# A change to a kernel

A Trainium2 kernel in Tile. Each change is traced through the code before it is run; then its result is given, and at the end why.

## The inputs

From the reference program:

~~~python
D_MODEL = 1024
BATCH = 1
SEQ = 1024
DEPTH = 1
CHUNK = 64
Q_BLOCK = 128
SB_HEADS = 8
SB_HEAD_DIM = 64
SB_WIDTH = SB_HEADS * SB_HEAD_DIM
GLA_HEADS = 4
GLA_KEY_WIDTH = D_MODEL // 2
GLA_VALUE_WIDTH = D_MODEL
GLA_DK = GLA_KEY_WIDTH // GLA_HEADS
GLA_DV = GLA_VALUE_WIDTH // GLA_HEADS
GLA_GATE_RANK = 16
GLA_GATE_TAU = 16.0
D_FF = 4 * D_MODEL
EPS = 1e-6
SPLIT_SIZES = (SB_WIDTH, SB_WIDTH, SB_WIDTH,
               GLA_KEY_WIDTH, GLA_KEY_WIDTH, GLA_VALUE_WIDTH, GLA_VALUE_WIDTH, GLA_GATE_RANK,
               D_MODEL, D_MODEL)
D_IN = 3 * SB_WIDTH + 2 * GLA_KEY_WIDTH + 2 * GLA_VALUE_WIDTH + GLA_GATE_RANK + 2 * D_MODEL
kernel_name = 'hybrid_stickbreak_gla_sqrelu_block'
_drawn_inputs = setup_inputs
def setup_inputs(seed: int = 0) -> dict:
    key = jax.random.key(seed)
    ks = jax.random.split(key, 16)
    f32 = jnp.float32
    def w(k, shape, fan_in):
        return jax.random.normal(k, shape, f32) * (fan_in ** -0.5)
    def gain(k, shape):
        return 1.0 + 0.02 * jax.random.normal(k, shape, f32)
    return {
        'x': jax.random.normal(ks[0], (BATCH, SEQ, D_MODEL), f32),
        'norm_mix': gain(ks[1], (DEPTH, D_MODEL)),
        'w_in': w(ks[2], (DEPTH, D_MODEL, D_IN), D_MODEL),
        'w_gate_up': w(ks[3], (DEPTH, GLA_GATE_RANK, GLA_KEY_WIDTH), GLA_GATE_RANK),
        'b_gate_up': 0.1 * jax.random.normal(ks[4], (DEPTH, GLA_KEY_WIDTH), f32),
        'gla_norm': gain(ks[5], (DEPTH, GLA_DV)),
        'w_proj_sb': w(ks[6], (DEPTH, SB_WIDTH, D_MODEL), SB_WIDTH),
        'w_proj_gla': w(ks[7], (DEPTH, GLA_VALUE_WIDTH, D_MODEL), GLA_VALUE_WIDTH),
        'w_out': w(ks[8], (DEPTH, D_MODEL, D_MODEL), D_MODEL),
        'norm_mlp': gain(ks[9], (DEPTH, D_MODEL)),
        'w_ff1': w(ks[10], (DEPTH, D_MODEL, D_FF), D_MODEL),
        'w_ff2': w(ks[11], (DEPTH, D_FF, D_MODEL), D_FF),
        'norm_final': gain(ks[12], (D_MODEL,)),
    }
def setup_inputs(seed=0):
    import zlib
    import numpy as np
    out = dict(_drawn_inputs(seed))
    spreads = {}
    factors = {'norm_mix': 3.29,
     'b_gate_up': 3.939,
     'gla_norm': 8.0,
     'norm_mlp': 10.855,
     'norm_final': 8.254}
    for name, (base, spread) in spreads.items():
        noise = np.random.default_rng([zlib.crc32(name.encode()), seed]).standard_normal(out[name].shape)
        drawn = base * np.exp(spread * noise) if base else spread * noise
        out[name] = __import__('jax').numpy.asarray(drawn.astype(out[name].dtype))
    for name, factor in factors.items():
        out[name] = (out[name] * factor).astype(out[name].dtype)
    return out
~~~

## The kernel

This version passes the check below. Parts that the changes do not touch are left out, as marked.

~~~python
from contextlib import ExitStack
import concourse.bass as bass
import concourse.tile as tile
from concourse import mybir
from concourse.masks import make_identity
from concourse._compat import with_exitstack
F32 = mybir.dt.float32
F32R = mybir.dt.float32r
I32 = mybir.dt.int32
AF = mybir.ActivationFunctionType
ALU = mybir.AluOpType
PSUM = bass.MemoryType.PSUM
DRAM = bass.MemoryType.DRAM
P = 128
T = 1024
D = 1024
NT = T // P
KT = D // P
HALF = 512
FF = 4096
NF = FF // P
EPS = 1e-6
SB_PAIRS = 4
SB_D = 64
G_HEADS = 4
DV = 256
RANK = 16
TAU = 16.0
LEVELS = (64, 32, 16, 8, 4, 2)
GLA_FILL = (1, 1, 0, 1, 1, 0, 1, 3)
VG_AHEAD = 1
VG_START = 2
MASK_AFTER = 4
WG_AFTER = 2
SB_GATES = (3, 2, 3)
SB_FILL = ((0, 1, 3, 2, 1, 2, 0, 1), (0, 1, 3, 1, 1, 1, 1, 1), (0, 1, 2, 2, 1, 2, 1, 1), (0, 2, 2, 2, 3, 1, 1, 1))
SBQ, SBK, SBV = 0, 512, 1024
GQ, GK, GV, GO, GL = 1536, 2048, 2560, 3584, 4608
GATE_A, GATE_B = 4624, 5648
@with_exitstack
def hybrid_block_kernel(ctx, tc, x, norm_mix, w_in, w_gate_up, b_gate_up, gla_norm, w_proj_sb, w_proj_gla,
# ... lines 42 to 45 left out
    w_out, w_ff1, w_ff2 = w_out[0], w_ff1[0], w_ff2[0]
    const = ctx.enter_context(tc.tile_pool(name="const", bufs=1))
    wp = ctx.enter_context(tc.tile_pool(name="wp", bufs=2))
    dram = ctx.enter_context(tc.tile_pool(name="dram", bufs=1, space=DRAM))
    small = ctx.enter_context(tc.tile_pool(name="small", bufs=4))
    nc.scalar.preload_act_table_set("natural_log_exp_and_others")
    ident = const.tile([P, P], F32, name="ident")
    make_identity(nc, ident)
    mhalf = const.tile([P, 1], F32, name="mhalf")
    nc.vector.memset(mhalf, -0.5)
    one = const.tile([P, 1], F32, name="one")
    nc.vector.memset(one, 1.0)
    mix_b = dram.tile([KT, P, T], F32, name="mix_b")
    gate_a = dram.tile([KT, P, T], F32, name="gate_a")
    gate_b = dram.tile([KT, P, T], F32, name="gate_b")
    o_gla = dram.tile([KT, P, T], F32, name="o_gla")
    def split_sb(hi, lo, src, hi_eng, lo_eng=nc.vector):
        if hi_eng is nc.scalar:
            nc.scalar.copy(out=hi, in_=src)
        else:
            hi_eng.tensor_copy(out=hi, in_=src)
        lo_eng.tensor_tensor(out=lo, in0=src, in1=hi.bitcast(F32), op=ALU.subtract)
    def load_w(shape, pieces, pool=None, tag="w", lo_eng=nc.vector, bufs=2):
        pool = pool or wp
        raw = wp.tile(shape, F32, tag="raw", name="raw", bufs=2)
        for dst, src in pieces(raw):
            nc.sync.dma_start(out=dst, in_=src)
        hi = pool.tile(shape, F32R, tag=tag + "hi", name="whi", bufs=bufs)
        lo = pool.tile(shape, F32R, tag=tag + "lo", name="wlo", bufs=bufs)
        split_sb(hi, lo, raw, nc.scalar, lo_eng)
        return hi, lo
    def load_cols(w, c0, nk=KT):
        return load_w([P, nk, P], lambda r: [(r, w[:, c0:c0 + P].rearrange("(k p) c -> p k c", p=P))])
    def load_nat(w, c0, pool=None, tag="w", lo_eng=nc.vector):
        return [load_w([P, 4, DV], lambda r: [(r, w[kh * 512:(kh + 1) * 512, c0:c0 + DV].rearrange("(k p) c -> p k c", p=P))],
                       pool=pool, tag=tag, lo_eng=lo_eng)
                for kh in range(2)]
    rstd_ins = []
    def rstd_of(ss, n):
        ms = small.tile([P, 1], F32, tag="ms", name="ms")
        if n == 1:
            nc.vector.tensor_scalar(out=ms, in0=ss, scalar1=EPS, scalar2=None, op0=ALU.add)
        else:
            nc.vector.scalar_tensor_tensor(out=ms, in0=ss[:, 0:1], scalar=EPS, in1=ss[:, 1:2], op0=ALU.add, op1=ALU.add)
        r = small.tile([P, 1], F32, tag="rstd", name="rstd")
        rstd_ins.append(nc.gpsimd.tensor_tensor(out=r, in0=ms, in1=mhalf, op=ALU.pow).ins)
        return r
    def square_sum(out, in_, ss, n):
        return nc.scalar.activation(out=out, in_=in_, func=AF.Square, scale=float(n) ** -0.5, accum_out=ss).ins
    def mm3(ps, sh, sl, mh, ml, first, last):
        nc.tensor.matmul(ps, lhsT=sh, rhs=mh, start=first, stop=False)
        nc.tensor.matmul(ps, lhsT=sh, rhs=ml, start=False, stop=False)
        nc.tensor.matmul(ps, lhsT=sl, rhs=mh, start=False, stop=last)
    big = ctx.enter_context(tc.tile_pool(name="big", bufs=1))
    def big_tiles(shape, name):
        return [tuple(big.tile(shape, F32R, tag=f"big_{t}{i}", name=f"{name}_{t}{i}") for t in ("hi", "lo")) for i in range(2)]
    ht = big_tiles([P, KT, HALF], "ht")
    ps_fill = ctx.enter_context(tc.tile_pool(name="ps_fill", bufs=2, space=PSUM))
    ps_stack = ExitStack()
    ps = ps_stack.enter_context(tc.tile_pool(name="ps", bufs=1, space=PSUM))
    def bank(shape, tag, bufs=1, name="bank"):
        return ps.tile(shape, F32, tag=tag, name=name, bufs=bufs)
    def transpose_hl(src, dst, tags, bufs=1):
        for kg in range(2):
            pt = (ps_fill if tags[kg] == "fill" else ps).tile([P, 4, P], F32, tag=tags[kg], name="pt", bufs=bufs)
            for j in range(4):
                nc.tensor.transpose(pt[:, j, :], src[kg][:, j * P:(j + 1) * P], ident)
            hi, lo = dst(kg)
            nc.scalar.copy(out=hi, in_=pt)
            nc.vector.tensor_tensor(out=lo, in0=pt, in1=hi.bitcast(F32), op=ALU.subtract)
    def proj_t(w, half):
        whi, wlo = w
        acc = ps_fill.tile([P, HALF], F32, tag="fill", name="mmt")
        hh, hl = ht[half]
        for k in range(KT):
            mm3(acc, whi[:, k, :], wlo[:, k, :], hh[:, k, :], hl[:, k, :], k == 0, k == KT - 1)
        return acc
    def proj_n(w, tt, n, ring="mm"):
        if ring == "fill":
            acc = ps_fill.tile([P, n], F32, tag="fill", name="mmn")
        else:
            acc = bank([P, n], "mm", 2, "mmn")
        sl = slice(tt % 4 * P, (tt % 4 + 1) * P)
        hh, hl = ht[tt // 4]
        per = KT // len(w)
        for k in range(KT):
            whi, wlo = w[k // per]
            mm3(acc, hh[:, k, sl], hl[:, k, sl], whi[:, k % per, :], wlo[:, k % per, :], k == 0, k == KT - 1)
        return acc
    stage = ctx.enter_context(tc.tile_pool(name="stage", bufs=2))
    fillers = []
    def fill(n=1):
        for _ in range(min(n, len(fillers))):
            fillers.pop(0)()
    def queue_unit(load, halves):
        w = []
        def half_unit(i):
            if not w:
                w.append(load())
            halves(w[0], i)
        for i in range(2):
            fillers.append(lambda i=i: half_unit(i))
    def queue_gate(c0, dst):
        def halves(w, half):
            acc = proj_t(w, half)
            raw = stage.tile([P, HALF], F32, tag="gate", name="gate", bufs=2)
            nc.scalar.copy(out=raw, in_=acc)
            nc.sync.dma_start(out=dst[:, half * HALF:(half + 1) * HALF], in_=raw)
        queue_unit(lambda: load_cols(w_in, c0), halves)
    gates = [(GATE_B + ct * P, gate_b[ct]) for ct in range(KT)] + [(GATE_A + ct * P, gate_a[ct]) for ct in range(KT)]
    gla_stack = ExitStack()
    gc = gla_stack.enter_context(tc.tile_pool(name="gc", bufs=1))
    gw = gla_stack.enter_context(tc.tile_pool(name="gw", bufs=1))
    NLEV = 7
    glow = gc.tile([96, T], F32R, name="glow")
# ... lines 161 to 164 left out
    def load_x(tt):
        halves = []
        for j in range(2):
            xt = gw.tile([P, HALF], F32, tag="lev", name="xt", bufs=NLEV)
            nc.sync.dma_start(out=xt, in_=x[tt * P:(tt + 1) * P, j * HALF:(j + 1) * HALF])
            halves.append(xt)
        x_tiles.append(halves)
    def norm_in(tt):
        halves = x_tiles[tt]
        ss = small.tile([P, 2], F32, tag="ss2", name="ss2")
        for j in range(2):
            junk = gw.tile([P, HALF], F32, tag="tmp", name="junk", bufs=2)
# ... lines 177 to 182 left out
        sl = slice(tt % 4 * P, (tt % 4 + 1) * P)
        hh, hl = ht[tt // 4]
        transpose_hl(halves, lambda kg: (hh[:, kg * 4:kg * 4 + 4, sl], hl[:, kg * 4:kg * 4 + 4, sl]),
                     (("sc", "tr"), ("st", "o"))[tt % 2])
    def load_vo(h, j, lo_eng=nc.vector):
        def pieces(r):
            rows = slice(2 * j * P, 2 * (j + 1) * P)
            return [(r[:, :, i * DV:(i + 1) * DV], w_in[rows, c0 + h * DV:c0 + (h + 1) * DV].rearrange("(k p) c -> p k c", p=P))
                    for i, c0 in enumerate((GV, GO))]
        return load_w([P, 2, 2 * DV], pieces, pool=gw, tag="wvo", lo_eng=lo_eng, bufs=4)
    load_x(0)
    for j in range(2):
        g = gw.tile([P, HALF], F32, tag="cs", name="g_mix", bufs=2)
# ... lines 196 to 201 left out
    for tt in range(1, NT):
# ... lines 203 to 205 left out
        if tt in (1, 2):
            vo.append(load_vo(0, tt + 1, nc.gpsimd))
    with tc.issue_after(norm_ins["act"][WG_AFTER]):
        bias_g = gc.tile([P, G_HEADS], F32, name="bias_g")
        nc.scalar.dma_start(out=bias_g, in_=b_gate_up[0].rearrange("(h p) -> p h", p=P))
        gain = gc.tile([P, 2], F32, name="gain")
        nc.scalar.dma_start(out=gain, in_=gla_norm[0].rearrange("(j p) -> p j", p=P))
        wg_raw = gw.tile([96, 512], F32, tag="lev", name="wg_raw", bufs=NLEV)
# ... lines 214 to 216 left out
    with tc.issue_after(norm_ins["dve"][WG_AFTER]):
        wg = gc.tile([96, 512], F32R, name="wg")
# ... lines 219 to 221 left out
    with tc.issue_after(rstd_ins[MASK_AFTER]):
        for H in (32, 16, 8, 4, 2, 1):
            nb = 64 // H
            mf = gw.tile([P, nb, H], F32, tag="on", name="mf", bufs=2)
# ... lines 226 to 230 left out
            mi = gc.tile([P, nb, H], I32, name=f"mask{H}")
            nc.vector.tensor_copy(out=mi, in_=mf)
            masks[H] = mi
        ones = gc.tile([P, P], F32R, name="ones")
        nc.gpsimd.memset(ones.bitcast(F32), 1.0)
    keep = gc.tile([P, 4, P], F32, name="keep")
    nc.gpsimd.memset(keep, 1.0)
    nc.gpsimd.memset(keep[:, :, 0:1], 0.0)
    wl_raw = gw.tile([P, KT, RANK], F32, tag="on", name="wl_raw", bufs=2)
    nc.scalar.dma_start(out=wl_raw, in_=w_in[:, GL:GL + RANK].rearrange("(k p) c -> p k c", p=P))
    wl = gw.tile([P, KT, 48], F32R, tag="lev", name="wl", bufs=NLEV)
    nc.gpsimd.memset(wl.bitcast(F32), 0.0)
    split_sb(wl[:, :, 0:RANK], wl[:, :, 32:48], wl_raw, nc.vector)
    def queue_gla_qk(h):
        res = [[None, None], [None, None]]
        def q_half(w, half):
            q1 = gw.tile([P, 4, 192], F32, tag="q1", name="q1", bufs=2)
            acc = proj_t(w, half)
            nc.scalar.mul(out=q1[:, :, 64:192], in_=acc.rearrange("p (c t) -> p c t", t=P), mul=float(P) ** -0.5)
            res[half][0] = q1
        def k_half(w, half):
            kT = gw.tile([P, 4, P], F32, tag="kT", name="kT", bufs=2)
            acc = proj_t(w, half)
            nc.scalar.copy(out=flat(kT), in_=acc)
            res[half][1] = kT
# ... lines 256 to 260 left out
    def flat(ap):
        return ap.rearrange("p c t -> p (c t)")
    def gla_pre(h, half, q1, kT):
        qv = q1[:, :, 64:192]
        cs = gw.tile([P, 4, P], F32, tag="cs", name="cs", bufs=2)
# ... lines 266 to 268 left out
        ab = gw.tile([P, HALF], F32, tag="tmp", name="ab", bufs=2)
# ... lines 270 to 272 left out
        la = gw.tile([P, HALF], F32, tag="la", name="la", bufs=1)
# ... lines 274 to 276 left out
        def fac(out, in_):
            nc.scalar.activation(out=out, in_=in_, func=AF.Exp, scale=1.0 / TAU)
# ... lines 279 to 283 left out
        e0 = gw.tile([P, 4, P], F32, tag="tmp", name="e0", bufs=2)
        fac(e0, cs)
        dec = gw.tile([P, 4], F32, tag="dec", name="dec", bufs=2)
        nc.vector.tensor_copy(out=dec, in_=e0[:, :, P - 1])
        nc.vector.tensor_tensor(out=e0, in0=e0, in1=qv, op=ALU.mult)
        qh_hi = gw.tile([P, 4, P], F32R, tag="qhh", name="qh_hi", bufs=1)
        qh_lo = gw.tile([P, 4, P], F32R, tag="qhl", name="qh_lo", bufs=1)
        split_sb(qh_hi, qh_lo, e0, nc.scalar)
        kh = gw.tile([P, 4, P], F32, tag="tmp", name="kh", bufs=2)
# ... lines 293 to 295 left out
        kt_hi = gw.tile([P, 4, P], F32R, tag="kth", name="kt_hi", bufs=1)
        kt_lo = gw.tile([P, 4, P], F32R, tag="ktl", name="kt_lo", bufs=1)
        pt = bank([P, 4, P], "tr", 1, "ptk")
        for j in range(4):
            nc.tensor.transpose(pt[:, j, :], kh[:, j, :], ident)
        nc.scalar.copy(out=kt_hi, in_=pt)
        nc.vector.tensor_tensor(out=kt_lo, in0=pt, in1=kt_hi.bitcast(F32), op=ALU.subtract)
        lev = {}
        for H in LEVELS:
            L = gw.tile([P, 4, P], F32, tag="lev", name=f"lev{H}", bufs=NLEV)
            def blk(ap):
                return ap.rearrange("p c (b two i) -> p c b two i", two=2, i=H)
            def side(ap, r):
                return blk(ap)[:, :, :, r, :]
            def merged(ap, r):
                return flat(ap).rearrange("p (b two i) -> p b two i", two=2, i=H)[:, :, r, :]
# ... lines 312 to 319 left out
        near_hi = gw.tile([P, 4, 192], F32R, tag="nrh", name="near_hi", bufs=1)
        near_lo = gw.tile([P, 4, 192], F32R, tag="nrl", name="near_lo", bufs=1)
# ... lines 322 to 324 left out
    def gla_vg(c, w):
        both = proj_n(w, c, 2 * DV)
        acc, psg = both[:, 0:DV], both[:, DV:2 * DV]
        v_hi = gw.tile([P, DV], F32R, tag="vhi", name="v_hi", bufs=3)
        v_lo = gw.tile([P, DV], F32R, tag="vlo", name="v_lo", bufs=3)
        nc.scalar.copy(out=v_hi, in_=acc)
        nc.vector.tensor_tensor(out=v_lo, in0=acc, in1=v_hi.bitcast(F32), op=ALU.subtract)
        sg = gw.tile([P, DV], F32, tag="silu", name="sg", bufs=3)
# ... lines 333 to 339 left out
    def gla_core(h, c, pre, vg):
# ... lines 341 to 353 left out
        sT = gw.tile([P, P], F32, tag="sT", name="sT", bufs=2)
        nc.vector.tensor_tensor(out=sT, in0=sc[:, 384:512], in1=ident, op=ALU.mult)
        nc.scalar.copy(out=sT[0:64, 64:128], in_=p64)
# ... lines 357 to 360 left out
        s_hi = gw.tile([P, P], F32R, tag="shi", name="s_hi", bufs=2)
        s_lo = gw.tile([P, P], F32R, tag="slo", name="s_lo", bufs=2)
# ... lines 363 to 368 left out
        if c < NT - 1:
            mm3(pk, kt_hi[:, j, :], kt_lo[:, j, :], v_hi, v_lo, True, True)
            sn = gw.tile([P, DV], F32, tag="state", name="sn", bufs=2)
# ... lines 372 to 376 left out
            n_hi = gw.tile([P, DV], F32R, tag="sthi", name="n_hi", bufs=2)
            n_lo = gw.tile([P, DV], F32R, tag="stlo", name="n_lo", bufs=2)
            split_sb(n_hi, n_lo, sn, nc.scalar)
            carry["state"] = (sn, n_hi, n_lo)
        on = gw.tile([P, DV], F32, tag="on", name="on", bufs=2)
        ss = small.tile([P, 1], F32, tag="ss", name="ss")
# ... lines 383 to 387 left out
        pt = carry["pt"]
        for d in range(2):
            nc.tensor.transpose(pt[:, d, c % 2, :], on[:, d * P:(d + 1) * P], ident)
        if c % 2 == 1:
            ot = gw.tile([P, 2, 256], F32, tag="ot", name="ot", bufs=2)
# ... lines 393 to 400 left out
    for half in range(2):
        sl = slice(half * HALF, (half + 1) * HALF)
        acc = bank([P, HALF], "mm", 2, "pgl")
# ... lines 404 to 406 left out
        gl = gw.tile([P, HALF], F32, tag="la", name="gl", bufs=1)
        nc.scalar.copy(out=gl[0:RANK, :], in_=acc[32:48, :])
        nc.vector.tensor_tensor(out=gl[0:RANK, :], in0=acc[0:RANK, :], in1=gl[0:RANK, :], op=ALU.add)
        nc.scalar.copy(out=glow[0:RANK, sl], in_=gl[0:RANK, :])
        nc.scalar.copy(out=glow[32:32 + RANK, sl], in_=gl[0:RANK, :])
# ... lines 412 to 442 left out
    xlow = ctx.enter_context(tc.tile_pool(name="xlow", bufs=1))
    o_sb = [xlow.tile([P, T], F32, tag=f"x{p}", name=f"o_sb{p}") for p in range(SB_PAIRS)]
    sb_stack = ExitStack()
    sp = sb_stack.enter_context(tc.tile_pool(name="sp", bufs=1))
    ps = sb_stack.enter_context(tc.tile_pool(name="ps_sb", bufs=1, space=PSUM))
    rows = (slice(0, 64), slice(64, 128))
    def queue_sb_values(g, res):
        w = []
        def value(tt):
            if not w:
                w.append(load_nat(w_in, SBV + g * DV))
            acc = proj_n(w[0], tt, DV, "fill")
            v2 = sp.tile([P, 4, 2, SB_D], F32R, tag="v2", name="v2", bufs=10)
            src = acc.rearrange("p (h d) -> p h d", d=SB_D)
            nc.scalar.copy(out=v2[:, :, 0, :], in_=src)
            nc.vector.tensor_tensor(out=v2[:, :, 1, :], in0=src, in1=v2[:, :, 0, :].bitcast(F32), op=ALU.subtract)
            res.insert(0, v2)
        return [lambda tt=tt: (value(tt + 1), value(tt)) for tt in range(NT - 2, -1, -2)]
    def queue_sb_qk(p):
        qs, ks, kl = [], [], []
        def q_half(w, half):
            if not qs:
                qs.extend(sp.tile([P, T], F32R, tag=f"qs{e}", name="qs", bufs=2) for e in range(2))
            sl = slice(half * HALF, (half + 1) * HALF)
            acc = proj_t(w, half)
            for e in range(2):
                me, other = rows[e], rows[1 - e]
                nc.scalar.copy(out=qs[e][me, sl], in_=acc[me, :])
                nc.vector.tensor_tensor(out=qs[e][other, sl], in0=acc[me, :], in1=qs[e][me, sl].bitcast(F32),
                                        op=ALU.subtract)
        def k_half(w, half):
            if not ks:
                ks.extend(sp.tile([P, T], F32R, tag=f"ks{e}", name="ks", bufs=2) for e in range(2))
                kl.extend(sp.tile([P, T], F32R, tag=f"kl{e}", name="kl", bufs=2) for e in range(2))
# ... lines 477 to 489 left out
    def sb_step(p, tp, e, qk, vs):
# ... lines 491 to 494 left out
        for i in range(2):
# ... lines 496 to 498 left out
            beta = sp.tile([P, width], F32, tag=f"beta{i}", name="beta", bufs=2)
            fail = sp.tile([P, width], F32, tag=f"fail{i}", name="fail", bufs=1)
# ... lines 501 to 518 left out
        for j0 in range(0, nblk, 2):
            pt = bank([P, 2, 2, P], "tr", 2, "ptw")
            w_hi = sp.tile([P, 2, 2, P], F32R, tag="w_hi", name="w_hi", bufs=2)
            w_lo = sp.tile([P, 2, 2, P], F32R, tag="w_lo", name="w_lo", bufs=2)
# ... lines 523 to 541 left out
        me, other = rows[e], rows[1 - e]
        nc.scalar.copy(out=oraw[me, :], in_=po[other, :])
        nc.vector.tensor_tensor(out=oraw[me, :], in0=po[me, :], in1=oraw[me, :], op=ALU.add)
    def sb_core(p, qk, vs, n_must):
        steps = [(tp, e) for tp in reversed(range(NT // 2)) for e in range(2)]
        given = 0
        for (tp, e), n in zip(steps, SB_FILL[p]):
            sb_step(p, tp, e, qk, vs)
            fill(n)
            given += n
        fill(n_must - given)
# ... lines 553 to 556 left out
    left = gates[n_gate:]
    for p in range(SB_PAIRS - 1):
        tail = fillers[:]
# ... lines 560 to 574 left out
    def load_b(half):
        bt.append(tuple(big.tile([P, KT, HALF], F32R, tag=f"big_{t}{half}", name=f"bt_{t}{half}") for t in ("hi", "lo")))
        for k in range(0, KT, 2):
            raw = wp.tile([P, 2, HALF], F32, tag="raw", name="raw", bufs=2)
            nc.sync.dma_start(out=raw, in_=o_gla[k:k + 2, :, half * HALF:(half + 1) * HALF].rearrange("k p t -> p k t"))
            split_sb(bt[half][0][:, k:k + 2, :], bt[half][1][:, k:k + 2, :], raw, nc.scalar)
    def queue_b(ct):
        def halves(w, half):
# ... lines 583 to 585 left out
            sg = stage.tile([P, HALF], F32, tag="gate", name="sg", bufs=2)
            nc.sync.dma_start(out=sg, in_=gate_b[ct][:, sl])
            nc.scalar.activation(out=sg, in_=sg, func=AF.Sigmoid)
            acc = ps_fill.tile([P, HALF], F32, tag="fill", name="pb")
# ... lines 590 to 603 left out
    ps = ctx.enter_context(tc.tile_pool(name="ps2", bufs=1, space=PSUM))
    xp = ctx.enter_context(tc.tile_pool(name="xp", bufs=1))
    wo_stack = ExitStack()
    wo_pool = wo_stack.enter_context(tc.tile_pool(name="wo_pool", bufs=1))
    wo = []
    def load_wo(pool, k):
        raw = wp.tile([P, D], F32, tag="raw", name="raw", bufs=2)
        load = nc.sync.dma_start(out=raw, in_=w_out[k * P:(k + 1) * P, :]).ins
        hi, lo = (pool.tile([P, D], F32R, name=f"wo_{t}{k}") for t in ("hi", "lo"))
        split_sb(hi, lo, raw, nc.scalar)
        wo.append((hi, lo))
        return load
    mixt = big_tiles([P, 4, KT, P], "mixt")
    with tc.tile_pool(name="ap", bufs=1) as ap:
        oa_hi = ap.tile([P, SB_PAIRS, T], F32R, name="oa_hi")
        oa_lo = ap.tile([P, SB_PAIRS, T], F32R, name="oa_lo")
# ... lines 620 to 624 left out
        for ct in range(KT):
# ... lines 626 to 628 left out
            for half in range(2):
                sl = slice(half * HALF, (half + 1) * HALF)
                ma = ap.tile([P, HALF], F32, tag="ma", name="ma", bufs=3)
                mb = ap.tile([P, HALF], F32, tag="mb", name="mb", bufs=3)
# ... lines 633 to 643 left out
    x2 = [xlow.tile([P, D], F32, tag=f"x{tt}", name=f"x2_{tt}") for tt in range(4)]
    x2 += [xp.tile([P, D], F32, name=f"x2_{tt}") for tt in range(4, NT)]
    col_halves = (slice(0, HALF), slice(HALF, D))
    def add_half(tt, ch, acc, dst, sums):
        sl = col_halves[ch]
        nc.vector.tensor_tensor(out=x2[tt][:, sl], in0=acc, in1=x2[tt][:, sl], op=ALU.add)
        if sums is not None:
            square_sum(dst, x2[tt][:, sl], sums[:, ch:ch + 1], D)
    with tc.tile_pool(name="op", bufs=1) as op_:
        for k in range(4, KT):
            last_load = load_wo(op_, k)
        g_row = xp.tile([P, D], F32, tag="grow", name="g_mlp", bufs=1)
        with tc.issue_after(last_load):
            for tt in range(NT):
                nc.sync.dma_start(out=x2[tt], in_=x[tt * P:(tt + 1) * P, :])
            nc.sync.dma_start(out=g_row, in_=norm_mlp[0].partition_broadcast(P))
        hns = []
        for t2 in range(NT // 2):
            accs = []
            todo = [(tt, ch) for tt in (2 * t2, 2 * t2 + 1) for ch in range(2)]
            for tt, ch in todo:
                accs.append(bank([P, HALF], "mm", 4, "pw"))
            order = [(k, i) for k in range(KT) for i in range(4)] if t2 == 0 else [(k, i) for i in range(4) for k in range(KT)]
            for k, i in order:
                tt, ch = todo[i]
                mh, ml = mixt[tt // 4]
                sl = slice(ch * HALF, (ch + 1) * HALF)
                mm3(accs[i], mh[:, tt % 4, k, :], ml[:, tt % 4, k, :], wo[k][0][:, sl], wo[k][1][:, sl], k == 0, k == KT - 1)
            for tt in (2 * t2, 2 * t2 + 1):
                hn = op_.tile([P, D], F32, tag="hn", name="hn", bufs=3)
                sums = small.tile([P, 2], F32, tag="ss2", name="sums")
                for ch in range(2):
                    add_half(tt, ch, accs[(tt % 2) * 2 + ch], hn[:, col_halves[ch]], sums)
                r = rstd_of(sums, 2)
                for sl in col_halves:
                    nc.vector.scalar_tensor_tensor(out=hn[:, sl], in0=x2[tt][:, sl], scalar=r, in1=g_row[:, sl],
                                                   op0=ALU.mult, op1=ALU.mult)
                hns.append(hn)
            if t2 == 1:
                h2t = big_tiles([P, 4, KT, P], "h2t")
            for tt in {0: (), 1: (0, 1, 2, 3), 2: (4, 5), 3: (6, 7)}[t2]:
                hh, hl = h2t[tt // 4]
                transpose_hl((hns[tt][:, :HALF], hns[tt][:, HALF:]), lambda kg: (hh[:, tt % 4, kg * 4:kg * 4 + 4, :], hl[:, tt % 4, kg * 4:kg * 4 + 4, :]),
                             ("tr", "fill"), 2)
    wo_stack.close()
    g_fin = xp.tile([P, D], F32, tag="grow", name="g_fin", bufs=1)
    nc.sync.dma_start(out=g_fin, in_=norm_final.partition_broadcast(P))
    GRP = 2
    with tc.tile_pool(name="fp", bufs=1) as fp:
        for g in range(NF // GRP):
            hid, w2 = [], []
            for u in range(GRP):
                f = g * GRP + u
                whi, wlo = load_cols(w_ff1, f * P)
                hh_, hl_ = (fp.tile([P, T], F32R, tag=t, name=t, bufs=3) for t in ("hd_hi", "hd_lo"))
                for half in range(2):
                    sl = slice(half * HALF, (half + 1) * HALF)
                    acc = bank([P, HALF], "mm", 4, "p1")
                    th, tl = h2t[half]
                    for k in range(KT):
                        mm3(acc, whi[:, k, :], wlo[:, k, :], th[:, :, k, :], tl[:, :, k, :], k == 0, k == KT - 1)
                    rl = fp.tile([P, HALF], F32, tag="rl", name="rl", bufs=2)
                    nc.scalar.activation(out=rl, in_=acc, func=AF.Relu)
                    nc.vector.scalar_tensor_tensor(out=rl, in0=acc, scalar=0.0, in1=rl, op0=ALU.max, op1=ALU.mult)
                    split_sb(hh_[:, sl], hl_[:, sl], rl, nc.scalar)
                hid.append((hh_, hl_))
                raw = wp.tile([P, D], F32, tag="raw", name="raw", bufs=2)
                nc.sync.dma_start(out=raw, in_=w_ff2[f * P:(f + 1) * P, :])
                hi = fp.tile([P, D], F32R, tag="w2hi", name="w2hi", bufs=3)
                lo = fp.tile([P, D], F32R, tag="w2lo", name="w2lo", bufs=3)
                split_sb(hi, lo, raw, nc.scalar)
                w2.append((hi, lo))
            final = g == NF // GRP - 1
            for tt in range(NT):
                tsl = slice(tt * P, (tt + 1) * P)
                fin = sums = None
                if final:
                    fin = wp.tile([P, D], F32, tag=("raw", "whi", "wlo")[tt % 3], name="fin", bufs=2)
                    sums = small.tile([P, 2], F32, tag="ss2", name="sums")
                for ch, sl in enumerate(col_halves):
                    acc = bank([P, HALF], "mm", 4, "p2")
                    for u in range(GRP):
                        mm3(acc, hid[u][0][:, tsl], hid[u][1][:, tsl], w2[u][0][:, sl], w2[u][1][:, sl],
                            u == 0, u == GRP - 1)
                    add_half(tt, ch, acc, acc, sums)
                    if final:
                        eng = nc.gpsimd if ch == 0 and tt < NT - 1 else nc.vector
                        eng.tensor_tensor(out=fin[:, sl], in0=x2[tt][:, sl], in1=g_fin[:, sl], op=ALU.mult)
                if final:
                    r = rstd_of(sums, 2)
                    c0, c1 = col_halves
                    nc.scalar.mul(out=fin[:, c0], in_=fin[:, c0], mul=r)
                    nc.sync.dma_start(out=out[tsl, c0], in_=fin[:, c0])
                    nc.vector.tensor_scalar(out=fin[:, c1], in0=fin[:, c1], scalar1=r, scalar2=None, op0=ALU.mult)
                    nc.scalar.dma_start(out=out[tsl, c1], in_=fin[:, c1])
_INS = ['x', 'norm_mix', 'w_in', 'w_gate_up', 'b_gate_up', 'gla_norm', 'w_proj_sb', 'w_proj_gla', 'w_out',
        'norm_mlp', 'w_ff1', 'w_ff2', 'norm_final']
_OUTS = [((1, 1024, 1024), 'float32')]
def kernel(**inputs):
# ... lines 743 to 749 left out
    for name in _INS:
        a = _np.ascontiguousarray(inputs[name])
        arrays[f"in_{name}_dram"] = a
        args.append(nc.dram_tensor(f"in_{name}_dram", a.shape, _mybir.dt.from_np(a.dtype), kind="ExternalInput").ap())
    for i, (shape, dtype) in enumerate(_OUTS):
        dt = _mybir.dt.from_np(_np.dtype(dtype))
        args.append(nc.dram_tensor(f"out_{i}_dram", shape, dt, kind="ExternalOutput").ap())
# ... lines 757 to 761 left out
~~~

## The check

Each version is built for the chip and then run in the instruction-level simulator with its race detector on. The run must end, and the outputs must be finite and agree with the reference within bounds. A version can fail by a data race, a semaphore race, a deadlock, NaN or inf, wrong values, a read of memory that it has not written, or a refusal by the build. The simulator fills memory that was never written with NaN and refuses most reads of bytes that still belong to an earlier tile. Tile gives a tile its slot at its first write; tiles of one tag take their slots in the order in which the code first writes them, while other ready work may be reordered; a deadlock over slots is found when the kernel is built.

## Change 1, to the kernel above

~~~diff
--- before.py
+++ after.py
@@ -59,6 +59,7 @@
     gate_a = dram.tile([KT, P, T], F32, name="gate_a")
     gate_b = dram.tile([KT, P, T], F32, name="gate_b")
     o_gla = dram.tile([KT, P, T], F32, name="o_gla")
+    x2_d = [dram.tile([P, D], F32, name=f"x2_d{tt}") for tt in range(NT)]
     def split_sb(hi, lo, src, hi_eng, lo_eng=nc.vector):
         if hi_eng is nc.scalar:
             nc.scalar.copy(out=hi, in_=src)
@@ -440,7 +441,8 @@
     fill(len(fillers))
     gla_stack.close()
     ps_stack.close()
-    xlow = ctx.enter_context(tc.tile_pool(name="xlow", bufs=1))
+    low_stack = ExitStack()
+    xlow = low_stack.enter_context(tc.tile_pool(name="xlow", bufs=1))
     o_sb = [xlow.tile([P, T], F32, tag=f"x{p}", name=f"o_sb{p}") for p in range(SB_PAIRS)]
     sb_stack = ExitStack()
     sp = sb_stack.enter_context(tc.tile_pool(name="sp", bufs=1))
@@ -602,9 +604,8 @@
     sb_core(SB_PAIRS - 1, qk, vals[1], 0)
     sb_stack.close()
     ps = ctx.enter_context(tc.tile_pool(name="ps2", bufs=1, space=PSUM))
-    xp = ctx.enter_context(tc.tile_pool(name="xp", bufs=1))
     wo_stack = ExitStack()
-    wo_pool = wo_stack.enter_context(tc.tile_pool(name="wo_pool", bufs=1))
+    wo_pool = wo_stack.enter_context(tc.tile_pool(name="wo_pool", bufs=1, side="right"))
     wo = []
     def load_wo(pool, k):
         raw = wp.tile([P, D], F32, tag="raw", name="raw", bufs=2)
@@ -641,101 +642,317 @@
                 hi, lo = (m[:, :, ct, :] for m in mixt[half])
                 m3 = ma.rearrange("p (a t) -> p a t", t=P)
                 split_sb(hi, lo, m3, nc.scalar)
-    x2 = [xlow.tile([P, D], F32, tag=f"x{tt}", name=f"x2_{tt}") for tt in range(4)]
-    x2 += [xp.tile([P, D], F32, name=f"x2_{tt}") for tt in range(4, NT)]
+    x2 = []
     col_halves = (slice(0, HALF), slice(HALF, D))
-    def add_half(tt, ch, acc, dst, sums):
-        sl = col_halves[ch]
-        nc.vector.tensor_tensor(out=x2[tt][:, sl], in0=acc, in1=x2[tt][:, sl], op=ALU.add)
-        if sums is not None:
-            square_sum(dst, x2[tt][:, sl], sums[:, ch:ch + 1], D)
-    with tc.tile_pool(name="op", bufs=1) as op_:
-        for k in range(4, KT):
-            last_load = load_wo(op_, k)
-        g_row = xp.tile([P, D], F32, tag="grow", name="g_mlp", bufs=1)
-        with tc.issue_after(last_load):
-            for tt in range(NT):
-                nc.sync.dma_start(out=x2[tt], in_=x[tt * P:(tt + 1) * P, :])
-            nc.sync.dma_start(out=g_row, in_=norm_mlp[0].partition_broadcast(P))
-        hns = []
-        for t2 in range(NT // 2):
-            accs = []
-            todo = [(tt, ch) for tt in (2 * t2, 2 * t2 + 1) for ch in range(2)]
-            for tt, ch in todo:
-                accs.append(bank([P, HALF], "mm", 4, "pw"))
-            order = [(k, i) for k in range(KT) for i in range(4)] if t2 == 0 else [(k, i) for i in range(4) for k in range(KT)]
-            for k, i in order:
-                tt, ch = todo[i]
-                mh, ml = mixt[tt // 4]
-                sl = slice(ch * HALF, (ch + 1) * HALF)
-                mm3(accs[i], mh[:, tt % 4, k, :], ml[:, tt % 4, k, :], wo[k][0][:, sl], wo[k][1][:, sl], k == 0, k == KT - 1)
-            for tt in (2 * t2, 2 * t2 + 1):
-                hn = op_.tile([P, D], F32, tag="hn", name="hn", bufs=3)
-                sums = small.tile([P, 2], F32, tag="ss2", name="sums")
-                for ch in range(2):
-                    add_half(tt, ch, accs[(tt % 2) * 2 + ch], hn[:, col_halves[ch]], sums)
-                r = rstd_of(sums, 2)
-                for sl in col_halves:
-                    nc.vector.scalar_tensor_tensor(out=hn[:, sl], in0=x2[tt][:, sl], scalar=r, in1=g_row[:, sl],
-                                                   op0=ALU.mult, op1=ALU.mult)
-                hns.append(hn)
-            if t2 == 1:
-                h2t = big_tiles([P, 4, KT, P], "h2t")
-            for tt in {0: (), 1: (0, 1, 2, 3), 2: (4, 5), 3: (6, 7)}[t2]:
-                hh, hl = h2t[tt // 4]
-                transpose_hl((hns[tt][:, :HALF], hns[tt][:, HALF:]), lambda kg: (hh[:, tt % 4, kg * 4:kg * 4 + 4, :], hl[:, tt % 4, kg * 4:kg * 4 + 4, :]),
-                             ("tr", "fill"), 2)
+    c_lo, c_hi = col_halves
+    def load_x2(tt):
+        x2.append(xlow.tile([P, D], F32, tag=f"x{tt % 4}", name=f"x2_{tt}"))
+        return nc.sync.dma_start(out=x2[tt], in_=x[tt * P:(tt + 1) * P, :])
+    def load_g(src):
+        g = []
+        for sl in col_halves:
+            g.append(stage.tile([P, HALF], F32, tag="gate", name="g_row", bufs=2))
+            nc.sync.dma_start(out=g[-1], in_=src[sl].partition_broadcast(P))
+        return g
+    def add(out, in0, in1, eng=nc.vector):
+        eng.tensor_tensor(out=out, in0=in0, in1=in1, op=ALU.add)
+    def sub(out, in0, in1, eng=nc.vector):
+        eng.tensor_tensor(out=out, in0=in0, in1=in1, op=ALU.subtract)
+    def bank4(n, name):
+        pool = ps_fill if n % 2 else ps
+        return pool.tile([P, HALF], F32, tag="fill" if n % 2 else "tr", name=name, bufs=2)
+    hp_stack = ExitStack()
+    hp = hp_stack.enter_context(tc.tile_pool(name="hp", bufs=1))
+    wo_pool = wo_stack.enter_context(tc.tile_pool(name="wo_pool2", bufs=1, side="right"))
+    for k in range(4, KT):
+        last_load = load_wo(wo_pool, k)
+    with tc.issue_after(last_load):
+        for tt in range(4):
+            load_x2(tt)
+        g_mlp = load_g(norm_mlp[0])
+    hns = []
+    parts = []
+    for t2 in range(NT // 2):
+        accs = []
+        todo = [(tt, ch) for tt in (2 * t2, 2 * t2 + 1) for ch in range(2)]
+        for tt, ch in todo:
+            accs.append(bank([P, HALF], "mm", 4, "pw"))
+        order = [(k, i) for k in range(KT) for i in range(4)] if t2 == 0 else [(k, i) for i in range(4) for k in range(KT)]
+        for k, i in order:
+            tt, ch = todo[i]
+            mh, ml = mixt[tt // 4]
+            sl = col_halves[ch]
+            mm3(accs[i], mh[:, tt % 4, k, :], ml[:, tt % 4, k, :], wo[k][0][:, sl], wo[k][1][:, sl], k == 0, k == KT - 1)
+        for tt in (2 * t2, 2 * t2 + 1):
+            hn = hp.tile([P, D], F32, tag="hn", name="hn", bufs=6)
+            sums = small.tile([P, 2], F32, tag="ss2", name="sums")
+            for ch, sl in enumerate(col_halves):
+                add(x2[tt][:, sl], accs[(tt % 2) * 2 + ch], x2[tt][:, sl])
+                square_sum(hn[:, sl], x2[tt][:, sl], sums[:, ch:ch + 1], D)
+            nc.sync.dma_start(out=x2_d[tt], in_=x2[tt])
+            r = rstd_of(sums, 2)
+            for ch, sl in enumerate(col_halves):
+                nc.vector.scalar_tensor_tensor(out=hn[:, sl], in0=x2[tt][:, sl], scalar=r, in1=g_mlp[ch],
+                                               op0=ALU.mult, op1=ALU.mult)
+            hns.append(hn)
+            if tt < 4:
+                load_x2(tt + 4)
+        if t2 == 1:
+            ha, hb = (big.tile([P, 4, KT, P], F32R, tag=f"big_{t}0", name=f"h2t_{t}") for t in ("hi", "lo"))
+            for tt in range(4):
+                transpose_hl((hns[tt][:, c_lo], hns[tt][:, c_hi]),
+                             lambda kg: (ha[:, tt, kg * 4:kg * 4 + 4, :], hb[:, tt, kg * 4:kg * 4 + 4, :]), ("tr", "fill"), 2)
+        for tt in range(2 * t2, 2 * t2 + 2):
+            if tt < 4:
+                continue
+            h0, h1 = hns[tt - 4], hns[tt]
+            st = hp.tile([P, D], F32, tag="st", name="st", bufs=2)
+            add(st[:, c_lo], h1[:, c_lo], h1[:, c_hi])
+            sub(st[:, c_hi], st[:, c_lo], h0[:, c_lo])
+            sub(h0[:, c_lo], h0[:, c_lo], h1[:, c_lo], nc.gpsimd)
+            sub(h0[:, c_hi], h0[:, c_hi], st[:, c_hi])
+            parts.append((st[:, c_hi], h0[:, c_lo], st[:, c_lo], h1[:, c_hi], h0[:, c_hi]))
     wo_stack.close()
-    g_fin = xp.tile([P, D], F32, tag="grow", name="g_fin", bufs=1)
-    nc.sync.dma_start(out=g_fin, in_=norm_final.partition_broadcast(P))
-    GRP = 2
-    with tc.tile_pool(name="fp", bufs=1) as fp:
-        for g in range(NF // GRP):
-            hid, w2 = [], []
-            for u in range(GRP):
-                f = g * GRP + u
-                whi, wlo = load_cols(w_ff1, f * P)
-                hh_, hl_ = (fp.tile([P, T], F32R, tag=t, name=t, bufs=3) for t in ("hd_hi", "hd_lo"))
-                for half in range(2):
-                    sl = slice(half * HALF, (half + 1) * HALF)
-                    acc = bank([P, HALF], "mm", 4, "p1")
-                    th, tl = h2t[half]
-                    for k in range(KT):
-                        mm3(acc, whi[:, k, :], wlo[:, k, :], th[:, :, k, :], tl[:, :, k, :], k == 0, k == KT - 1)
-                    rl = fp.tile([P, HALF], F32, tag="rl", name="rl", bufs=2)
-                    nc.scalar.activation(out=rl, in_=acc, func=AF.Relu)
-                    nc.vector.scalar_tensor_tensor(out=rl, in0=acc, scalar=0.0, in1=rl, op0=ALU.max, op1=ALU.mult)
-                    split_sb(hh_[:, sl], hl_[:, sl], rl, nc.scalar)
-                hid.append((hh_, hl_))
-                raw = wp.tile([P, D], F32, tag="raw", name="raw", bufs=2)
-                nc.sync.dma_start(out=raw, in_=w_ff2[f * P:(f + 1) * P, :])
-                hi = fp.tile([P, D], F32R, tag="w2hi", name="w2hi", bufs=3)
-                lo = fp.tile([P, D], F32R, tag="w2lo", name="w2lo", bufs=3)
+    sop_stack = ExitStack()
+    sop = sop_stack.enter_context(tc.tile_pool(name="sop", bufs=1, side="right"))
+    sbig = [big.tile([P, 2, 4, 4, P], F32R, tag=f"big_{t}1", name=f"s_{t}") for t in ("hi", "lo")]
+    s_ops = [tuple(b[:, i] for b in sbig) for i in range(2)]
+    s_ops += [tuple(sop.tile([P, 4, 4, P], F32R, name=f"s_{t}{i}") for t in ("hi", "lo")) for i in range(2, 5)]
+    n_tr = 0
+    def transpose_parts(js):
+        nonlocal n_tr
+        for j in js:
+            for o in range(5):
+                pt = bank4(n_tr, "pt").rearrange("p (k c) -> p k c", c=P)
+                n_tr += 1
+                for k in range(4):
+                    nc.tensor.transpose(pt[:, k, :], parts[j][o][:, k * P:(k + 1) * P], ident)
+                hi, lo = (t[:, j] for t in s_ops[o])
+                nc.scalar.copy(out=hi, in_=pt)
+                sub(lo, pt, hi.bitcast(F32))
+    def op_k(o):
+        if o == "A11":
+            return lambda k: (ha[:, :, k, :], hb[:, :, k, :])
+        if o == "A12":
+            return lambda k: (ha[:, :, 4 + k, :], hb[:, :, 4 + k, :])
+        return lambda k: tuple(t[:, :, k, :] for t in s_ops[("S2", "S3", "S1", "A22", "S4").index(o)])
+    n_pr = 0
+    def product(w, o):
+        nonlocal n_pr, n_tr
+        if n_pr % 2:
+            acc = bank4(n_tr, "pq")
+            n_tr += 1
+        else:
+            acc = bank([P, HALF], "mm", 4, "pq")
+        n_pr += 1
+        mv = op_k(o)
+        for k in range(4):
+            mh, ml = mv(k)
+            mm3(acc, w[0][:, k, :], w[1][:, k, :], mh, ml, k == 0, k == 3)
+        return acc
+    pools2 = [wp]
+    n_st = [0, 0]
+    def ring(shape, dtype, kind):
+        i = kind == "raw"
+        pool = pools2[n_st[i] % len(pools2)]
+        if kind != "whi":
+            n_st[i] += 1
+        return pool.tile(shape, dtype, tag=kind, name=kind, bufs=2)
+    def pair(srcs):
+        whi = ring([P, 2, 4, P], F32R, "whi")
+        wlo = ring([P, 2, 4, P], F32R, "wlo")
+        if srcs[0].shape[1] == 2:
+            split_sb(whi, wlo, srcs[0], nc.scalar)
+        else:
+            for i, src in enumerate(srcs):
+                split_sb(whi[:, i], wlo[:, i], src, nc.scalar)
+        return [(whi[:, i], wlo[:, i]) for i in range(2)]
+    aops = {o: dram.tile([NF // 2, P, HALF], F32, name=f"aop_{o}") for o in ("A11", "A12", "A22", "S1", "S2", "S3", "S4")}
+    def ff1(g):
+        raw = []
+        for kh in range(2):
+            raw.append(ring([P, 4, 2 * P], F32, "raw"))
+            nc.sync.dma_start(out=raw[kh], in_=w_ff1[kh * HALF:(kh + 1) * HALF, g * 2 * P:(g + 1) * 2 * P]
+                              .rearrange("(k p) c -> p k c", p=P))
+        b11, b12 = raw[0][:, :, :P], raw[0][:, :, P:]
+        b21, b22 = raw[1][:, :, :P], raw[1][:, :, P:]
+        def temp(tag, pool, shape=(P, HALF)):
+            return pool.tile(list(shape), F32, tag=tag, name=tag, bufs=2 if pool is not sop else 1)
+        def relu_sq(c):
+            nc.vector.scalar_tensor_tensor(out=c, in0=c, scalar=0.0, in1=c, op0=ALU.max, op1=ALU.mult)
+        def store(o, c):
+            nc.sync.dma_start(out=aops[o][g], in_=c)
+        w11, w21 = pair((b11, b21))
+        ta = temp("ta", sop, (P, 2, 4, P))
+        sub(ta[:, 1], b12, b11, nc.gpsimd)
+        sub(ta[:, 0], b22, ta[:, 1], nc.gpsimd)
+        t2_, t1_ = pair((ta,))
+        tb = temp("tb", sop, (P, 2, 4, P))
+        sub(tb[:, 0], b22, b12, nc.gpsimd)
+        sub(tb[:, 1], b21, ta[:, 0], nc.gpsimd)
+        p1 = temp("p1", sop)
+        nc.scalar.copy(out=p1, in_=product(w11, "A11"))
+        if g == 0:
+            transpose_parts((0, 1))
+        pa = product(w21, "A12")
+        if g == 0:
+            transpose_parts((2, 3))
+            hp_stack.close()
+            low_stack.close()
+            pools2.append(ctx.enter_context(tc.tile_pool(name="s2", bufs=1)))
+            fp_stack = ExitStack()
+            pools.append(fp_stack.enter_context(tc.tile_pool(name="fp", bufs=1)))
+            pools.append(fp_stack)
+        fp = pools[0]
+        a11 = temp("a11", fp)
+        add(a11, pa, p1)
+        relu_sq(a11)
+        store("A11", a11)
+        u2 = p1
+        add(u2, product(t2_, "S2"), p1)
+        pc = product(t1_, "S1")
+        p5 = temp("p5", sop)
+        nc.scalar.copy(out=p5, in_=pc)
+        add(p5, p5, u2, nc.gpsimd)
+        t3_, t4_ = pair((tb,))
+        u3 = temp("u3", sop)
+        add(u3, product(t3_, "S3"), u2)
+        a22 = temp("a22", fp)
+        add(a22, pc, u3)
+        relu_sq(a22)
+        store("A22", a22)
+        w22 = pair((b22,))[0]
+        a21 = temp("a21", fp)
+        add(a21, product(t4_, "A22"), u3)
+        relu_sq(a21)
+        s1 = temp("s1", fp)
+        add(s1, a21, a22, nc.gpsimd)
+        store("S1", s1)
+        sub(a21, a11, a21, nc.gpsimd)
+        store("S3", a21)
+        s2 = temp("s2", fp)
+        sub(s2, s1, a11, nc.gpsimd)
+        store("S2", s2)
+        a12 = temp("a12", fp)
+        add(a12, product(w22, "S4"), p5)
+        relu_sq(a12)
+        store("A12", a12)
+        s4 = temp("s4", fp)
+        sub(s4, a12, s2, nc.gpsimd)
+        store("S4", s4)
+    pools = []
+    for g in range(NF // 2):
+        ff1(g)
+    pools[1].close()
+    sop_stack.close()
+    r3_stack = ctx.enter_context(tc.tile_pool(name="r3", bufs=1, side="right"))
+    xf = ctx.enter_context(tc.tile_pool(name="xf", bufs=1))
+    def resident(name, pool, tags):
+        return [pool.tile([P, 8, HALF], F32, tag=t, name=f"{name}{i}") for i, t in enumerate(tags)]
+    def load_b(out, kk, dd, k):
+        f = 2 * k + kk
+        nc.sync.dma_start(out=out, in_=w_ff2[f * P:(f + 1) * P, col_halves[dd]])
+    NK = NF // 2
+    TAIL = 3
+    n_ring = 0
+    def product2(n, o, b_of, tail=False):
+        nonlocal n_ring
+        accs = [bank([P, HALF], "mm", 4, "pp") if n % 2 == 0 else bank4(i, "pp") for i in range(4)]
+        held = []
+        for k in range(NK):
+            pool = pools2[n_ring % 2]
+            n_ring += 1
+            raw = pool.tile([P, 2, HALF], F32, tag="raw", name="raw", bufs=2)
+            nc.sync.dma_start(out=raw[:, 0], in_=aops[o][k])
+            b = b_of(k, raw[:, 1])
+            hi = pool.tile([P, 2, HALF], F32R, tag="whi", name="whi", bufs=2)
+            lo = pool.tile([P, 2, HALF], F32R, tag="wlo", name="wlo", bufs=2)
+            if b is None:
                 split_sb(hi, lo, raw, nc.scalar)
-                w2.append((hi, lo))
-            final = g == NF // GRP - 1
-            for tt in range(NT):
-                tsl = slice(tt * P, (tt + 1) * P)
-                fin = sums = None
-                if final:
-                    fin = wp.tile([P, D], F32, tag=("raw", "whi", "wlo")[tt % 3], name="fin", bufs=2)
-                    sums = small.tile([P, 2], F32, tag="ss2", name="sums")
-                for ch, sl in enumerate(col_halves):
-                    acc = bank([P, HALF], "mm", 4, "p2")
-                    for u in range(GRP):
-                        mm3(acc, hid[u][0][:, tsl], hid[u][1][:, tsl], w2[u][0][:, sl], w2[u][1][:, sl],
-                            u == 0, u == GRP - 1)
-                    add_half(tt, ch, acc, acc, sums)
-                    if final:
-                        eng = nc.gpsimd if ch == 0 and tt < NT - 1 else nc.vector
-                        eng.tensor_tensor(out=fin[:, sl], in0=x2[tt][:, sl], in1=g_fin[:, sl], op=ALU.mult)
-                if final:
-                    r = rstd_of(sums, 2)
-                    c0, c1 = col_halves
-                    nc.scalar.mul(out=fin[:, c0], in_=fin[:, c0], mul=r)
-                    nc.sync.dma_start(out=out[tsl, c0], in_=fin[:, c0])
-                    nc.vector.tensor_scalar(out=fin[:, c1], in0=fin[:, c1], scalar1=r, scalar2=None, op0=ALU.mult)
-                    nc.scalar.dma_start(out=out[tsl, c1], in_=fin[:, c1])
+            else:
+                split_sb(hi[:, 0], lo[:, 0], raw[:, 0], nc.scalar)
+                split_sb(hi[:, 1], lo[:, 1], b, nc.scalar)
+            held.append((k, hi, lo))
+            if tail and NK - TAIL <= k < NK - 1:
+                continue
+            for i in range(4):
+                for kk, hi, lo in held:
+                    sl = slice(i * P, (i + 1) * P)
+                    mm3(accs[i], hi[:, 0, sl], lo[:, 0, sl], hi[:, 1], lo[:, 1], kk == 0, kk == NK - 1)
+            held = []
+        return accs
+    def streamed(kk, dd):
+        return lambda k, raw: load_b(raw, kk, dd, k)
+    r1 = resident("r1", big, ("big_hi0", "big_lo0"))
+    r2 = resident("r2", big, ("big_hi1", "big_lo1"))
+    r3 = resident("r3", r3_stack, ("r3a", "r3b"))
+    def at(r, k):
+        return r[k // 8][:, k % 8]
+    def b11(k, raw):
+        load_b(at(r1, k), 0, 0, k)
+        return at(r1, k)
+    def t1(k, raw):
+        load_b(at(r2, k), 0, 1, k)
+        sub(at(r1, k), at(r2, k), at(r1, k), nc.gpsimd)
+        return at(r1, k)
+    def t2(k, raw):
+        load_b(at(r3, k), 1, 1, k)
+        sub(at(r1, k), at(r3, k), at(r1, k), nc.gpsimd)
+        return at(r1, k)
+    def t3(k, raw):
+        sub(at(r2, k), at(r3, k), at(r2, k), nc.gpsimd)
+        return at(r2, k)
+    def t4(k, raw):
+        load_b(raw, 1, 0, k)
+        sub(at(r1, k), raw, at(r1, k), nc.gpsimd)
+        return at(r1, k)
+    u, v = (xf.tile([P, 4, HALF], F32, name=t) for t in ("u", "v"))
+    x3 = [xf.tile([P, 4, D], F32, name=f"x3_{i}") for i in range(2)]
+    p2 = product2(0, "A12", streamed(1, 0))
+    for tt in range(NT):
+        nc.sync.dma_start(out=x3[tt // 4][:, tt % 4, :], in_=x2_d[tt])
+    g_fin = load_g(norm_final)
+    for i in range(4):
+        add(x3[0][:, i, c_lo], p2[i], x3[0][:, i, c_lo])
+    p1 = product2(1, "A11", b11)
+    for i in range(4):
+        nc.scalar.copy(out=u[:, i], in_=p1[i])
+        add(x3[0][:, i, c_lo], p1[i], x3[0][:, i, c_lo])
+    p5 = product2(2, "S1", t1)
+    for i in range(4):
+        nc.scalar.copy(out=v[:, i], in_=p5[i])
+        add(x3[0][:, i, c_hi], p5[i], x3[0][:, i, c_hi])
+        add(x3[1][:, i, c_hi], v[:, i], x3[1][:, i, c_hi], nc.gpsimd)
+    p6 = product2(3, "S2", t2)
+    for i in range(4):
+        add(u[:, i], p6[i], u[:, i])
+        add(x3[0][:, i, c_hi], u[:, i], x3[0][:, i, c_hi], nc.gpsimd)
+    p7 = product2(4, "S3", t3)
+    for i in range(4):
+        add(u[:, i], p7[i], u[:, i])
+        for sl in col_halves:
+            add(x3[1][:, i, sl], u[:, i], x3[1][:, i, sl], nc.gpsimd)
+    def finish(tt, acc, ch):
+        xt = x3[tt // 4][:, tt % 4, :]
+        tsl = slice(tt * P, (tt + 1) * P)
+        sums = small.tile([P, 2], F32, tag="ss2", name="sums")
+        now, other = col_halves[ch], col_halves[1 - ch]
+        square_sum(v[:, tt % 4], xt[:, other], sums[:, 0:1], D)
+        nc.gpsimd.tensor_tensor(out=xt[:, other], in0=xt[:, other], in1=g_fin[1 - ch], op=ALU.mult)
+        add(xt[:, now], acc, xt[:, now])
+        square_sum(acc, xt[:, now], sums[:, 1:2], D)
+        nc.vector.tensor_tensor(out=xt[:, now], in0=xt[:, now], in1=g_fin[ch], op=ALU.mult)
+        r = rstd_of(sums, 2)
+        nc.scalar.mul(out=xt[:, other], in_=xt[:, other], mul=r)
+        nc.sync.dma_start(out=out[tsl, other], in_=xt[:, other])
+        nc.vector.tensor_scalar(out=xt[:, now], in0=xt[:, now], scalar1=r, scalar2=None, op0=ALU.mult)
+        nc.scalar.dma_start(out=out[tsl, now], in_=xt[:, now])
+    p4 = product2(5, "A22", t4)
+    for i in range(4):
+        finish(4 + i, p4[i], 0)
+    p3 = product2(6, "S4", lambda k, raw: at(r3, k), tail=True)
+    for i in range(4):
+        finish(i, p3[i], 1)
 _INS = ['x', 'norm_mix', 'w_in', 'w_gate_up', 'b_gate_up', 'gla_norm', 'w_proj_sb', 'w_proj_gla', 'w_out',
         'norm_mlp', 'w_ff1', 'w_ff2', 'norm_final']
 _OUTS = [((1, 1024, 1024), 'float32')]
~~~

### Trace

1. Hunks in order.
- `x2_d`: eight DRAM tiles [128,1024].
- `xlow` moves to `low_stack`.
- `xp` is removed; `wo_pool` goes to `side="right"`.
- The output projection is rewritten: `x2` reuses tags `x0..x3`, gains use tag `gate` (bufs 2), `hn` gets bufs 6, `st` bufs 2, and `ha/hb` take `big_*0`.
- New `ff1`: seven products per column pair, `sbig` in `big_*1`, pool `sop`, DRAM `aops`, PSUM tags `mm` (4), `tr` (2), `fill` (2), pools `s2` and `fp`.
- New `product2` and `finish`: `r1/r2` in `big`, pools `r3` and `xf`.

2. Tags `x0..x3`, one slot each. `x2_4` takes `x0` once the readers of `x2_0` end: the add, the square, the `x2_d` store and the scaling. All come before `load_x2(tt + 4)` in the code, so there is no cycle. Appends run 4,5,6,7, matching `x2[tt]`.

3. Tag `hn`, six slots. Tiles 0..5 fill them in t2 = 0..2. At t2 = 3, `hns[6]` needs a slot that one of these six frees, say that of `hns[0]`. Who reads `hns[0]` last? `sub(h0[:, c_lo], ...)` and `sub(h0[:, c_hi], ...)` rewrite it, and both halves go into `parts[0]`, read by `transpose_parts((0, 1))` inside `ff1(0)`. Those transposes come later in the code than the t2 = 3 writes, so the question is whether they depend on `hns[6]`. They need `hns[0]`, `hns[4]`, `st` number 0, a PSUM slot and the destinations `s_ops`.

4. Destinations. `s_ops[2..4]` lie in `sop`, opened after `wo_stack.close()` on the same right side, so they wait for the readers of `wo`: the t2 = 3 matmuls. `sbig` takes `big_*1` from `mixt[1]`, last read by the same matmuls. Those matmuls write four `mm` tiles whose slots come from t2 = 2, freed by its adds. They do not need `hns[6]`, so transposes (0,1) have their destinations.

5. Order within tags `tr` and `fill`. Before `transpose_parts((0, 1))` comes `product(w11, "A11")` with `n_pr = 0`, an `mm` tile. `mm` is then held by the four t2 = 3 accumulators, freed by `add(x2[tt][:, sl], accs[...], ...)`, which does not need `hn`; `square_sum` is the first to write `hn`. The ten `pt` tiles, n_tr 0..9, alternate `tr` and `fill` and each frees after its copy and subtract. So `parts[0]` and `parts[1]` can drain, freeing `hns[0]`, `hns[1]` and both `st` slots for tt = 6, 7, provided ready work overtakes the blocked `square_sum`. Slots are given at first write, and other ready work may be reordered. Tag `ss2`, first written by that blocked square, is not used by the transposes. `pa` (n_pr = 1, n_tr = 10, `tr`) comes next and holds its slot through `transpose_parts((2, 3))`: n_tr 11..20 use `fill` five times and the other `tr` slot five times, which rotates as each frees. `pa` is read by `add(a11, pa, p1)`, whose `fp` space waits for the release of `hp`, that is for transposes (2,3). If `tr` slots come from a free pool this resolves; strict rotation would make the second `pt` wait on `pa`. Allocation is from a free pool.

6. SBUF at the output projection, KiB per partition. `wp`: raw, whi, wlo at 4×2 each = 24. `big` 64. `stage` 4. `const` and `small` about 1.1. Base 93.1. `xlow` 16, `wo_pool` 32, `wo_pool2` 32, `hp` 24 + 8 = 32: 205.1. In bytes: 24576 + 65536 + 4096 + 16384 + 32768 + 32768 + 32768 = 208896. Add `ident` 512, `mhalf` and `one`, and four small tags × 4 slots. The Trainium skill, "SBUF — State Buffer", gives about 208 KiB = 212992, leaving 4096 bytes, enough at 32-byte padding (about 1100). The passing version held xp 20, wo 32, op 44, xlow 16 = 112, the same 112 as here.

7. SBUF in `ff1`. `sop`: six operand tiles of 4·4·128·4 = 8 KiB = 48; `ta`, `tb` 4 each; `p1`, `p5`, `u3` 2 each: 62. With `hp` and `xlow` open: 48 + 62 = 110, under 112. After both close: `s2` 24, `fp` seven tags × 2 × 2 = 28, `sop` 62: 114. Bytes: 94208 + 116736 = 210944, plus about 1100 = 212044, under 212992 by some 950 bytes. The tags of `fp` are a11, a22, a21, s1, s2, a12, s4: seven. It fits narrowly against a rounded limit. Last phase: `s2` 24, `r3` 32, `xf` 8 + 8 + 32 = 48: 104. Closing order per side is last-opened first: hp, xlow; fp; sop.

8. Algebra of `ff1`. S1 = A21+A22, S2 = S1−A11, S3 = A11−A21, S4 = A12−S2; the `parts` order (S2, S3, S1, A22, S4) matches `op_k`. `ha/hb` are transposed at t2 = 1, before `h0` is overwritten. T1 = B12−B11, T2 = B22−T1, T3 = B22−B12, `tb[:, 1]` = B21−T2. U2 = A11B11 + S2T2. C11 = A11B11 + A12B21. U3 = U2 + S3T3. C22 = U3 + S1T1. C21 = U3 + A22(B21−T2). C12 = U2 + S1T1 + S4B22. All agree with the seven-product scheme.

9. `relu_sq`: `in0=c, scalar=0.0, in1=c, op0=max, op1=mult` gives max(c,0)·c, right, with both inputs in SBUF. Every GpSimd operand (`ta`, `tb`, `p5`, `s1`, `r*`, `x3`, `u`, `v` among them) is SBUF; each vector add has one PSUM input. `pc` is read by scalar and vector; Tile serializes same-bank pairs.

10. Rings in `ff1`. For g = 0 both raws fill `wp`'s two slots, with no third until g = 1. Pairs: first two in `wp` (both slots); `w11/w21` free after `pa`; the third (n = 2) goes to `wp` again, free by then, the fourth to `s2`. `pair((b22,))`: shape[1] = 4, only index 0 is written and only `[0]` read. `pair((ta,))` has shape[1] = 2. Later groups alternate pools with at most two pairs live.

11. `product2`. `aops[o][k]` is [hidden column, token], the stationary side; row block f = 2k + kk matches columns g·256 + kk·128. Out11 = P(A12,B21) + P1; out12 = P5 + U2 + S4B22; out22 = P5 + U3; out21 = U3 + A22(B21−T2). The adds give exactly these. `r1` goes B11, T1, T2, B21−T2 in place; `r2` B12, then T3. The tail holds k = 13, 14, 15: pools alternate, two in one pool of two slots, one in the other. `kk == 0` starts each separate bank. Odd n takes two `tr` and two `fill`.

12. `g_fin` takes `gate` after `g_mlp` is released. `x2_d` and `aops` are written before being read. `finish` squares each half before its gain; `v` serves as junk after its last read.

13. Weighing. No fault is certain. The risks are the 950-byte margin of step 7, then a slot cycle over `hn`, `st` and `tr` in steps 3 to 5, then extra rounding from cancellation, small with hi/lo splits. The riskiest new access is the write of `hns[6]` into a reused slot of `hn`; `transpose_parts((0, 1))` frees one without depending on `hns[6]` or `hns[7]`. A pass is forecast.

Verdict before the run: it passes the check (chance of passing: 62 in 100).

### Result

The version passed the check. It also gave the right result on a Trainium2 chip.

## Why change 1 passed

A near version was refused by the build:

~~~text
ValueError: Not enough space for pool "fp" with 28 kb per partition, max_allocated=0 in MemoryType.SB. There was 26.78125 kb per partition left
  Pool allocated at kernel.py:803
  line 976, in kernel: hybrid_block_kernel(tc, *args)
~~~

From that version to this one:

~~~diff
--- before.py
+++ after.py
@@ -794,7 +794,8 @@
         nc.scalar.copy(out=p1, in_=product(w11, "A11"))
         if g == 0:
-            transpose_parts((0, 1, 2))
-            pa = product(w21, "A12")
-            transpose_parts((3,))
+            transpose_parts((0, 1))
+        pa = product(w21, "A12")
+        if g == 0:
+            transpose_parts((2, 3))
             hp_stack.close()
             low_stack.close()
@@ -804,12 +805,10 @@
             pools.append(fp_stack)
         fp = pools[0]
-        u2 = temp("u2", sop)
-        add(u2, product(t2_, "S2"), p1)
-        if g:
-            pa = product(w21, "A12")
         a11 = temp("a11", fp)
         add(a11, pa, p1)
         relu_sq(a11)
         store("A11", a11)
+        u2 = p1
+        add(u2, product(t2_, "S2"), p1)
         pc = product(t1_, "S1")
         p5 = temp("p5", sop)
~~~

The tightest place of the new code is SBUF at the moment pool `fp` opens inside `ff1(0)`. The rule comes from the message: the build refuses a pool larger than the space left. `fp` holds seven tags (`a11`, `a22`, `a21`, `s1`, `s2`, `a12`, `s4`) × 2 slots × 2 KiB = 28 KiB, the figure in the message.

The near version had `u2 = temp("u2", sop)`, one more [128, 512] fp32 tile of 2 KiB. That makes `sop` 64 KiB instead of 62 and leaves 26.78125, which is 1.21875 KiB short. `u2 = p1` gives those 2 KiB back: 28.78125 left, a margin of 0.78125 KiB or 800 bytes (derived from the message, not printed by a run).

The alias is sound because of the order of the lines. `add(a11, pa, p1)` reads the plain product first. Only then does `add(u2, product(t2_, "S2"), p1)` overwrite it, and later lines read it as `u2`. The near version formed `u2` before `a11`, so `p1` had to survive and a second tile was needed. The alias with that earlier order would add S2·T2 into `a11` (not run).

The trace in hindsight. The forecast was right. Step 7 decided it: `fp` 28, `sop` 62, `s2` 24, named as the first risk. Its margin is false: "under 212992 by some 950 bytes", repeated in step 13; the near version's message gives 26.78125 + 2 − 28 = 800 bytes. Step 9's "each vector add has one PSUM input" is also false as written: `add(st[:, c_lo], h1[:, c_lo], h1[:, c_hi])` runs on the vector engine with both inputs in SBUF; what holds is at most one PSUM input. No step named `u2 = p1` as the saving or checked that `add(a11, pa, p1)` precedes the overwrite. Step 5 closed the `tr` slot question on builder behaviour ("Allocation is from a free pool"); step 6's 32 for `wo_pool` rested on left-out lines. The build settles the slot-cycle doubt of steps 3 to 5; the simulator and chip results settle the rounding doubt for these inputs.

To carry over. When a change opens a pool while others stay open and the SBUF sum lands within a few KiB of the limit, count every tag × slots × bytes at that opening. Where a tile is saved by an alias such as `u2 = p1`, check that the last read of the old value comes before the in-place write.
